# A change to a kernel

A Trainium2 kernel in Tile. Each change is traced through the code before it is run; then its result is given, and at the end why.

## The inputs

From the reference program:

~~~python
D_MODEL = 1024
BATCH = 1
SEQ = 256
DEPTH = 2
CTX_LEN = 256
GRID_W = 64
N_MIXERS = 4
Q_BLOCK = 128
ROPE_THETA = 10000.0
NORM_EPS = 1e-6
N_MOD = 9
D_FF = 2816
NEG_INF = -1e30
DA_QK_DIM = 64
DA_HEADS = D_MODEL // (2 * DA_QK_DIM)
DA_V_DIM = 2 * DA_QK_DIM
DA_QKV = 2 * DA_HEADS * 2 * DA_QK_DIM + DA_HEADS * DA_V_DIM
GA_HEAD_DIM = 128
GA_HEADS = D_MODEL // GA_HEAD_DIM
GA_KV_HEADS = 2
MLA_HEADS = 16
MLA_Q_RANK = 256
MLA_KV_RANK = 128
MLA_NOPE_DIM = 64
MLA_ROPE_DIM = 32
MLA_V_DIM = 64
SWA_HEAD_DIM = 64
SWA_HEADS = D_MODEL // SWA_HEAD_DIM
SWA_KV_HEADS = 2
WINDOW = 128
BAND = Q_BLOCK + 2 * WINDOW
DEPTH_2 = 1
HEAD_DIM = 64
DSA_GROUPS = ((128, 1), (512, 4), (2048, 16))
DSA_HEADS_PER_GROUP = 4
DSA_HEADS = DSA_HEADS_PER_GROUP * len(DSA_GROUPS)
MOBA_HEADS = 8
MOBA_BLOCK = 256
MOBA_TOPK = 3
MOBA_Q_CHUNK = 64
D_FF_2 = ((8 * D_MODEL // 3 + 127) // 128) * 128
DSA_WIDTH = DSA_HEADS * HEAD_DIM
MOBA_WIDTH = MOBA_HEADS * HEAD_DIM
EPS = 1e-6
NEG = -1e30
def setup_inputs(seed=0):
    out = dict(first_inputs(seed))
    for name, value in second_inputs(seed + 1).items():
        if name != "x":
            out[name + "_2"] = value
    return out
def setup_inputs(seed=0):
    import zlib
    import numpy as np
    out = dict(_drawn_inputs(seed))
    spreads = {}
    factors = {'da_subln': 4.321,
     'ga_q_norm': 8.0,
     'ga_k_norm': 8.0,
     'norm_ffn1_2': 8.0,
     'norm_mix_2': 8.0,
     'norm_ffn2_2': 23.447,
     'norm_final_2': 8.123}
    for name, (base, spread) in spreads.items():
        noise = np.random.default_rng([zlib.crc32(name.encode()), seed]).standard_normal(out[name].shape)
        drawn = base * np.exp(spread * noise) if base else spread * noise
        out[name] = __import__('jax').numpy.asarray(drawn.astype(out[name].dtype))
    for name, factor in factors.items():
        out[name] = (out[name] * factor).astype(out[name].dtype)
    return out
~~~

## The kernel

This version passes the check below. Parts that the changes do not touch are left out, as marked.

~~~python
from contextlib import ExitStack
import concourse.bass as bass
import concourse.tile as tile
from concourse import mybir
from concourse._compat import with_exitstack
F32 = mybir.dt.float32
F32R = mybir.dt.float32r
AF = mybir.ActivationFunctionType
ALU = mybir.AluOpType
AX = mybir.AxisListType
P = 128
D = 1024
KB = D // P
S = 256
DFF = 2816
NJ = DFF // P
EPS = 1e-6
GA_SCALE = 128.0 ** -0.5
N_RAW = 5
N_WS = 8
N_SCR = 6
N_ARENA = 37
class Split:
    def __init__(self, pool, tag, name, nblk, width, lazy=False):
        self.width = width
        self.kpu = 1024 // width
        n = -(-nblk // self.kpu)
        self.hi, self.lo = [None] * n, [None] * n
        self.new = lambda c: pool.tile([P, self.kpu, width], F32R, tag=tag, name=f"{name}_{c}")
        if not lazy:
            for u in range(n):
                self.make(u)
    def make(self, u):
        self.hi[u], self.lo[u] = self.new(f"h{u}"), self.new(f"l{u}")
    def at(self, which, k, c0=0, c1=None):
        if self.hi[k // self.kpu] is None:
            self.make(k // self.kpu)
        u = (self.hi if which == 0 else self.lo)[k // self.kpu]
        return u[:, k % self.kpu, c0:(self.width if c1 is None else c1)]
class Pair:
    def __init__(self, pool, name, nblk):
        self.u = [pool.tile([P, 2, 512], F32R, tag="u", name=f"{name}_p{u}") for u in range(nblk // 2)]
    def both(self, k):
        return self.u[k // 2][:, k % 2, :]
    def at(self, which, k, c0=0, c1=S):
        return self.both(k)[:, S * which + c0:S * which + c1]
class Rec:
    pass
class Order:
    def __init__(self):
        self.todo = []
    def add(self, due, fn):
        self.todo.append((due, len(self.todo), fn))
    def steps(self, due, steps):
        for dt, fn in steps:
            self.add(due + dt, fn)
    def issue(self):
        for _, _, fn in sorted(self.todo, key=lambda x: x[:2]):
            fn()
class Kern:
    def __init__(self, ctx, tc, a):
# ... lines 62 to 64 left out
        ep = lambda **kw: ctx.enter_context(tc.tile_pool(**kw))
# ... lines 66 to 78 left out
    def nm(self, s):
        self.n += 1
        return f"{s}{self.n}"
    def ps(self):
        return self.psp.tile([P, 512], F32, tag="ps", name=self.nm("ps"))
    def unit(self, shape, dt=F32):
        return self.ar.tile(shape, dt, tag="u", name=self.nm("u"))
    def scr(self, shape):
        return self.scrp.tile(shape, F32, tag="scr", name=self.nm("scr"))
    def small(self, n):
        return self.sm.tile([P, n], F32, tag=f"sm{n}", name=self.nm("sm"))
    def asplit(self, nblk, width, lazy=False):
        return Split(self.ar, "u", self.nm("s"), nblk, width, lazy)
    def split(self, hi, lo, src):
        self.nc.scalar.activation(hi, src, AF.Copy)
        self.nc.vector.tensor_tensor(lo, src, hi.bitcast(F32), ALU.subtract)
    def split_scaled(self, hi, lo, src, scale):
        self.nc.scalar.activation(hi, src, AF.Copy, scale=scale)
        self.nc.vector.scalar_tensor_tensor(lo, src, scale, hi.bitcast(F32), ALU.mult, ALU.subtract)
    def mm3(self, out, lhi, llo, rhi, rlo, start, stop):
        mm = self.nc.tensor.matmul
        mm(out, lhi, rhi, start=start, stop=False)
        mm(out, lhi, rlo, start=False, stop=False)
        mm(out, llo, rhi, start=False, stop=stop)
    def mm_pair(self, out, w, x, n):
        mm = self.nc.tensor.matmul
        for b in range(n - 1):
            mm(out, w(b)[0], x.both(b), start=b == 0, stop=False)
        for b in range(n):
            mm(out[:, 0:S], w(b)[1], x.at(0, b), start=False, stop=False)
        mm(out, w(n - 1)[0], x.both(n - 1), start=False, stop=True)
    def halves(self, p):
        f = self.scr([P, S])
        self.nc.scalar.activation(f, p[:, S:512], AF.Copy)
        self.nc.vector.tensor_tensor(f, f, p[:, 0:S], ALU.add)
        return f
    def wdma(self, src, shape):
        raw = self.rawp.tile(shape, F32, tag="raw", name=self.nm("raw"))
        self.nc.sync.dma_start(raw, src)
        return raw
    def wsplit(self, raw, arena=False):
        shape = raw.shape
        if arena:
            hi, lo = self.unit(shape, F32R), self.unit(shape, F32R)
        else:
            hi = self.wsp.tile(shape, F32R, tag="ws", name=self.nm("wh"))
            lo = self.wsp.tile(shape, F32R, tag="ws", name=self.nm("wl"))
        self.split(hi, lo, raw)
        return hi, lo
    def wload(self, src, shape, arena=False):
        return self.wsplit(self.wdma(src, shape), arena)
    def wdma256(self, w, c0):
        return [
            self.wdma(w[512 * x:512 * x + 512, c0:c0 + 256].rearrange("(k p) c -> p k c", p=P), [P, 4, 256])
            for x in range(2)
        ]
    def wcols(self, w, c0, nk=KB):
        return self.wload(w[:, c0:c0 + P].rearrange("(k p) c -> p k c", p=P), [P, nk, P])
    def wrows(self, w, k, arena=False):
        return self.wload(w[k * P:(k + 1) * P, :], [P, D], arena)
    def wpair(self, w, kp, c0, n=512, arena=False):
        return self.wload(
            w[kp * 256:(kp + 1) * 256, c0:c0 + n].rearrange("(k p) c -> p k c", p=P), [P, 2, n], arena
        )
    def setup(self):
        nc, a, cp = self.nc, self.a, self.cp
        self.ident = cp.tile([P, P], F32, name="ident")
        nc.sync.dma_start(self.ident, a["k_ident"])
        self.junk = cp.tile([P, 512], mybir.dt.bfloat16, name="junk")
        self.mhalf = cp.tile([P, 1], F32, name="mhalf")
# ... lines 149 to 154 left out
        self.sc = cp.tile([P, KB, 32], F32, name="sc")
# ... lines 156 to 161 left out
        self.mods = [cp.tile([P, 72, 2], F32, name=f"mods{i}") for i in range(2)]
        self.amod = [cp.tile([P, 3, 2, KB], F32, name=f"amod{i}") for i in range(2)]
        self.gmod = [cp.tile([P, 3, 2, KB], F32, name=f"gmod{i}") for i in range(2)]
        self.sel = cp.tile([P, 2, 2], F32, name="sel")
        self.ones = cp.tile([P, 2, 32], F32, name="ones")
# ... lines 167 to 171 left out
    def setup_late(self):
        nc, a, cp = self.nc, self.a, self.cp
        self.adab.append(self.cols(a["ada_b"][1].rearrange("(k p) -> k p", p=P), 72, "adab1"))
        n2 = self.scr([24, P])
        for i, nme in enumerate(("norm_ffn1_2", "norm_mix_2", "norm_ffn2_2")):
            nc.scalar.dma_start(n2[8 * i:8 * i + 8, :], a[nme].rearrange("b (k p) -> (b k) p", p=P))
        self.n2 = self.cols(None, 24, "n2c", rows=n2)
    def cols(self, src, n, name, rows=None):
        nc = self.nc
        if rows is None:
            rows = self.scr([n, P])
            nc.scalar.dma_start(rows, src)
        pt = self.ps()
        nc.tensor.transpose(pt[:, 0:n], rows, self.ident[0:n, 0:n])
        t = self.cp.tile([P, n], F32, name=name)
        nc.vector.tensor_copy(t, pt[:, 0:n])
        return t
# ... lines 189 to 236 left out
    def modulations(self, groups):
        self.pending += [x for g in groups for x in ((False, self.ada_sums(*g)), (True, self.ada_columns(*g)))]
    def fill(self, n=1, psum=True):
        while n and self.pending and (psum or not self.pending[0][0]):
            if next(self.pending[0][1], self) is self:
                self.pending.pop(0)
            else:
                n -= 1
    def mod_a(self, i, j):
        for s in range(2):
            m = 3 * j + 1
            self.nc.vector.scalar_tensor_tensor(
                self.amod[i][:, j, s, :], self.mods[i][:, m * 8:m * 8 + 8, s], 1.0,
                self.ng[:, (6 * i + 2 * j) * 8:(6 * i + 2 * j) * 8 + 8], ALU.add, ALU.mult,
            )
    def mod_g(self, i, j):
        for s in range(2):
            m = 3 * j + 2
            self.nc.vector.scalar_tensor_tensor(
                self.gmod[i][:, j, s, :], self.mods[i][:, m * 8:m * 8 + 8, s],
                1.0 if j == 1 else 0.5,
                self.ng[:, (6 * i + 2 * j + 1) * 8:(6 * i + 2 * j + 1) * 8 + 8], ALU.mult, ALU.mult,
            )
    def gate_rows(self):
        nc = self.nc
        for i, j in self.rows_due:
            pt = self.ps()
            nc.tensor.transpose(pt[0:16, 0:P], self.gmod[i][:, j, :, :].rearrange("p s k -> p (s k)"), self.ident)
            rows = self.scr([16, P])
            nc.vector.tensor_copy(rows, pt[0:16, 0:P])
            self.grow[i, j] = self.dp.tile([2, D], F32, name=f"grow{i}{j}")
            nc.sync.dma_start(self.grow[i, j].rearrange("s (k p) -> (s k) p", p=P), rows)
        self.rows_due = []
    def spread(self, row):
        g = self.unit([P, D])
        self.nc.sync.dma_start(g, row.to_broadcast([P, D]))
        return g
    def table(self, func):
        self.nc.scalar.activation(self.small(1), self.mhalf, func)
    def half_squares(self, src, ss):
        self.nc.scalar.activation(self.junk, src, AF.Square, scale=1.0 / 32, accum_out=ss)
    def rstd(self, ss):
        nc = self.nc
        v, r = self.small(1), self.small(1)
        nc.vector.scalar_tensor_tensor(v, ss[:, 0:1], EPS, ss[:, 1:2], ALU.add, ALU.add)
        nc.gpsimd.tensor_tensor(r, v, self.mhalf, ALU.pow)
        return r
    def rstd_of(self, ss, n, width):
        nc = self.nc
        v = self.small(width)
        nc.vector.tensor_scalar(v, ss, 1.0 / n, EPS, ALU.mult, ALU.add)
        r = self.small(width)
        nc.gpsimd.tensor_tensor(r, v, self.mhalf[:, 0:1].to_broadcast([P, width]), ALU.pow)
        return r
    def gated(self, h, y, g, half):
        nc = self.nc
        st = Rec()
        st.yg = []
        def products(k):
            if k == 0:
                st.ss = self.small(2)
            t = self.scr([P, 512])
            nc.vector.tensor_tensor(t, y[k], g[:, k * 512:(k + 1) * 512], ALU.mult)
            self.half_squares(y[k], st.ss[:, k:k + 1])
            st.yg.append(t)
        def stat():
            st.r = self.rstd(st.ss)
        def add():
            for k in range(2):
                sl = slice(k * 512, (k + 1) * 512)
                nc.vector.scalar_tensor_tensor(h[:, sl], st.yg[k], st.r, h[:, sl], ALU.mult, ALU.add)
        return [(-half, lambda: products(0)), (0.0, lambda: products(1)), (1.6, stat), (2.6, add)], 3.61, 0.6
    def plain(self, h, y, half, w=0.5):
        def add(k):
            sl = slice(k * 512, (k + 1) * 512)
            self.nc.vector.scalar_tensor_tensor(h[:, sl], y[k], w, h[:, sl], ALU.mult, ALU.add)
        return [(-half, lambda: add(0)), (0.0, lambda: add(1))], 0.8, half
    def begin(self, lT, nk, nt, w, tail):
        c = Rec()
        c.lT, c.nk, c.nt, c.w, c.tail = lT, nk, nt, w, tail
        c.y = [None] * nt
        c.ws = {}
        c.done = set()
        return c
    def load_rows(self, c, ks, arena=False):
        for kk in ks:
            c.ws[kk] = self.wrows(c.w, kk, arena)
    def piece(self, c, t, ks, halves=(0, 1)):
        if c.y[t] is None:
            c.y[t] = [self.ps(), self.ps()]
        for hf in halves:
            sl = slice(hf * 512, (hf + 1) * 512)
            for k in ks:
                hi, lo = c.ws[k]
                self.mm3(c.y[t][hf], c.lT.at(0, k, t * P, (t + 1) * P), c.lT.at(1, k, t * P, (t + 1) * P),
                         hi[:, sl], lo[:, sl], k == 0, k == c.nk - 1)
                c.done.add((t, k))
# ... lines 334 to 346 left out
        step = 0.216 * 6 * tail
# ... lines 348 to 359 left out
    def to_features(self, out_hi, out_lo, src, nb, scale=1.0):
        pt = self.ps().rearrange("p (b t) -> p b t", t=P)
        for b in range(nb):
            self.nc.tensor.transpose(pt[:, b, :], src[:, b * P:(b + 1) * P], self.ident)
        self.split_scaled(out_hi, out_lo, pt[:, 0:nb, :], scale)
    def transposed_probs(self, pT, p, t, nk):
        pt = self.ps().rearrange("p (b t) -> p b t", t=P)
        for b in range(nk):
            self.nc.tensor.transpose(pt[:, b, :], p[:, b * P:(b + 1) * P], self.ident)
        sl = slice(t * P, (t + 1) * P)
        self.split(pT[0][:, 0:nk, sl], pT[1][:, 0:nk, sl], pt[:, 0:nk, :])
    def pipeline(self, items, stages, lags):
        for step in range(len(items) + max(x for x in lags if x is not None)):
            for fn, lag in zip(stages, lags):
                if lag is None:
                    fn(step)
                elif 0 <= step - lag < len(items):
                    fn(items[step - lag])
class Phase:
    T = S
    def __init__(self, k):
        self.k = k
        self.nc = k.nc
        self.a = k.a
        self.nt = self.T // P
    def scale(self, s):
        raise NotImplementedError
    def bias(self, s):
        return None
    def stats(self, t, half=0.0):
        k, h = self.k, self.h[t]
        st = Rec()
        def squares(hf):
            if hf == 0:
                st.ss = k.small(2)
            k.half_squares(h[:, hf * 512:(hf + 1) * 512], st.ss[:, hf:hf + 1])
        def rstd():
            st.r = k.rstd(st.ss)
        def rows():
            self.xn[t] = k.unit([P, D])
            for hf in range(2):
                sl = slice(hf * 512, (hf + 1) * 512)
                self.nc.vector.tensor_scalar(self.xn[t][:, sl], h[:, sl], st.r, None, ALU.mult)
        return [(-half, lambda: squares(0)), (0.0, lambda: squares(1)), (1.0, rstd), (1.8, rows)], 1.85
    def turn(self, tiles, blocks):
# ... lines 405 to 411 left out
        A, B = self.scale(s), self.bias(s)
# ... lines 413 to 424 left out
        self.xT = k.asplit(KB, self.T) if self.T == 512 else Pair(k.ar, k.nm("s"), KB)
# ... lines 426 to 443 left out
    def lead(self, o, t_end):
        pass
    def columns(self, p, w, t0, t1, blocks=range(KB)):
        hi, lo = w
        for b in blocks:
            self.k.mm3(p[:, t0:t1], hi[:, b, :], lo[:, b, :],
                       self.xT.at(0, b, t0, t1), self.xT.at(1, b, t0, t1), b == 0, b == KB - 1)
    def tokens(self, pp, w, kp, tiles, n=512):
        hi, lo = w
        for t in tiles:
            for q in range(2):
                b = 2 * kp + q
                self.k.mm3(pp[t][:, 0:n], self.xT.at(0, b, t * P, (t + 1) * P), self.xT.at(1, b, t * P, (t + 1) * P),
                           hi[:, q, :], lo[:, q, :], b == 0, b == KB - 1)
class Modulated(Phase):
    def __init__(self, k, i, j):
        self.i, self.j = i, j
        super().__init__(k)
    def scale(self, s):
        return self.k.amod[self.i][:, self.j, s, :]
    def bias(self, s):
        m = 3 * self.j
        return self.k.mods[self.i][:, m * 8:m * 8 + 8, s]
    def gates(self):
        self.k.gate_rows()
        self.g = [self.k.spread(self.k.grow[self.i, self.j][s:s + 1, :]) for s in range(self.nout // 2)]
    def residual(self, t, y, half):
        return self.k.gated(self.h[t], y, self.g[t // 2], half)
class Ffn:
    def next_pair(self, q, jp):
        k = self.k
        w, c0 = (self.wg, self.wu)[q]
        self.w[q] = [k.wsplit(x) for x in k.wdma256(w, c0 + jp * 256)]
        self.p[q] = [k.ps(), k.ps()]
    def lead(self, o, t_end):
# ... lines 479 to 484 left out
        def dma(q):
            if q == 0:
                self.raw = [None, None]
            w, c0 = (self.wg, self.wu)[q]
            self.raw[q] = k.wdma256(w, c0)
        def split(q):
            self.w[q] = [k.wsplit(x) for x in self.raw[q]]
            self.p[q] = [k.ps(), k.ps()]
# ... lines 493 to 497 left out
    def lead_tokens(self, o, t_end):
        k = self.k
        self.w, self.p = [None, None], [[None, None] for _ in range(2)]
        self.tw, raw, self.tok = {}, {}, {}
        parts = [(0, 0), (0, 1), (1, 0)]
        def dma(jp, q):
            w, c0 = (self.wg, self.wu)[q]
            raw[jp, q] = k.wdma256(w, c0 + jp * 256)
        def split(jp, q):
            self.tw[jp, q] = [k.wsplit(x, arena=jp > 0) for x in raw[jp, q]]
        for n, (jp, q) in enumerate(parts):
            o.add(t_end - 18.63 + 2.57 * n, lambda jp=jp, q=q: dma(jp, q))
            o.add(t_end - 18.63 + 1 + 2.57 * n, lambda jp=jp, q=q: split(jp, q))
            for t in range(2):
                at = (self.go, self.ready[1] + 0.97 + .1)[t]
                o.add(at + 2.6 * n, lambda jp=jp, q=q, t=t: self.token_half(jp, q, t))
    def token_half(self, jp, q, t):
        if q == 0:
            self.tok[jp, t] = self.k.ps()
        p = self.tok[jp, t][:, 256 * q:256 * q + 256]
        for b in range(KB):
            hi, lo = self.tw[jp, q][b // 4]
            self.k.mm3(p, self.xT.at(0, b, t * P, (t + 1) * P), self.xT.at(1, b, t * P, (t + 1) * P),
                       hi[:, b % 4, :], lo[:, b % 4, :], b == 0, b == KB - 1)
    def token_post(self, jp, t):
        k, nc = self.k, self.nc
        p = self.tok[jp, t]
        sg, hf = k.scr([P, 256]), k.scr([P, 256])
        nc.scalar.activation(sg, p[:, 0:256], AF.Silu)
        nc.vector.tensor_tensor(hf, sg, p[:, 256:512], ALU.mult)
        def turn():
            u, b0, sl = 2 * jp // 4, 2 * jp % 4, slice(t * P, (t + 1) * P)
            k.to_features(self.hT.hi[u][:, b0:b0 + 2, sl], self.hT.lo[u][:, b0:b0 + 2, sl], hf, 2)
        return turn
    def half(self, q, c, t0, t1):
        p = self.p[q][c]
        cc = slice(c * P, (c + 1) * P)
        w = lambda b: [x[:, b % 4, cc] for x in self.w[q][b // 4]]
        if self.T == S:
            self.k.mm_pair(p, w, self.xT, KB)
            return
        for b in range(KB):
            self.k.mm3(p[:, t0:t1], *w(b), self.xT.at(0, b, t0, t1), self.xT.at(1, b, t0, t1), b == 0, b == KB - 1)
    def gate_values(self, pg):
        k, T = self.k, self.T
        x = k.halves(pg) if T == S else pg
        sg = x if T == S else k.scr([P, T])
        self.nc.scalar.activation(sg, x, AF.Silu)
        return sg
    def post(self, j, sg, pu):
        k, T = self.k, self.T
        if T == S:
            pu = k.halves(pu)
        hf = k.scr([P, T])
        self.nc.vector.tensor_tensor(hf, sg, pu, ALU.mult)
        k.split(self.hT.at(0, j), self.hT.at(1, j), hf)
    def body(self, nxt):
        k, T = self.k, self.T
# ... lines 556 to 559 left out
        if T == S:
            first = 2
            self.begun = 0
            (w, c0) = self.wu
            self.tw[1, 1] = [k.wsplit(x) for x in k.wdma256(w, c0 + 256)]
            self.next_pair(0, first)
            for t in range(2):
# ... lines 567 to 574 left out
        for jp in range(first, NJ // 2):
            t0 = self.begun if jp == 0 else 0
            pg = [None, None]
            for q in range(2):
                p = self.p[q]
                for c in range(2):
                    if t0 < T:
                        self.half(q, c, t0, T)
                    if jp:
                        k.fill(2 if q + c == 2 and jp % 2 else 1)
                    if late:
                        late.pop(0)()
# ... lines 587 to 600 left out
    def __init__(self, k, i, j, T):
        self.T = T
        super().__init__(k, i, j)
        self.nout = self.nt
        w = self.a["ffn_w_in"][i, j // 2]
        self.wg, self.wu, self.wd = (w, 0), (w, DFF), self.a["ffn_w_out"][i, j // 2]
class FirstFfn(ModFfn):
    def start(self):
        nc, k, a = self.nc, self.k, self.a
        self.begun = self.T
        self.xT = k.asplit(KB, self.T)
        self.xn = [None] * 4
        self.p = [[k.ps() for _ in range(2)] for _ in range(2)]
# ... lines 614 to 619 left out
        def dma_mod(b):
            mod.append([
                k.wdma(a["ada_w"][0, :, q * D + b * P:q * D + (b + 1) * P].rearrange("(k p) c -> p k c", p=P),
                       [P, KB, P]) for q in range(2)])
        def dma_w(x):
            w[x] = [k.wdma(src[512 * x:512 * x + 512, c0:c0 + 256].rearrange("(k p) c -> p k c", p=P), [P, 4, 256])
                    for src, c0 in (self.wg, self.wu)]
        def split_w(x):
            for q in range(2):
                self.w[q][x] = k.wsplit(w[x][q])
        def mod_products(b):
            pm = k.ps()
            for kk in range(KB):
                for q in range(2):
                    g = 32 * (2 * (kk % 2) + q)
                    nc.tensor.matmul(pm[g:g + 32, 0:P], k.sc[:, kk, :], mod[b][q][:, kk, :],
                                     start=kk < 2, stop=kk >= KB - 2)
            ms = k.scr([P, P])
            nc.scalar.activation(ms, pm[:, 0:P], AF.Copy)
            return pm, ms
        def mod_columns(b, pm, ms):
            pc = pm[:, 256:260].rearrange("p (q s) -> p q s", q=2)
            nc.tensor.matmul(pc, ms, k.sel, start=True, stop=True)
            mv = k.mods[0].rearrange("p (m k) s -> p m k s", k=KB)[:, 0:2, b, :]
            bv = k.adab[0].rearrange("p (m k) -> p m k", k=KB)[:, 0:2, b:b + 1]
            nc.vector.tensor_tensor(mv, pc, bv.to_broadcast([P, 2, 2]), ALU.add)
            nc.vector.scalar_tensor_tensor(k.amod[0][:, 0, :, b], k.mods[0][:, KB + b, :], 1.0,
                                           k.ng[:, b:b + 1].to_broadcast([P, 2]), ALU.add, ALU.mult)
        def turn_in(b):
            pt = k.ps()
            for t in range(4):
                nc.tensor.transpose(pt[:, t * P:(t + 1) * P], self.xn[t][:, b * P:(b + 1) * P], k.ident)
            return pt
        def modulate(b, pt):
            f = k.scr([P, self.T])
            for s in range(2):
                sl = slice(s * S, (s + 1) * S)
                nc.scalar.activation(f[:, sl], pt[:, sl], AF.Identity,
                                     scale=self.scale(s)[:, b:b + 1], bias=self.bias(s)[:, b:b + 1])
            hi, lo = self.xT.at(0, b), self.xT.at(1, b)
            nc.vector.tensor_copy(hi, f)
            nc.vector.tensor_tensor(lo, f, hi.bitcast(F32), ALU.subtract)
        def products(b, q):
            for c in range(2):
                hi, lo = self.w[q][b // 4]
                cc = slice(c * P, (c + 1) * P)
                k.mm3(self.p[q][c], hi[:, b % 4, cc], lo[:, b % 4, cc], self.xT.at(0, b), self.xT.at(1, b),
                      b == 0, b == KB - 1)
        dma_mod(0)
        dma_w(0)
# ... lines 670 to 676 left out
        pt = None
        for b in range(KB + 1):
            if b < KB:
                pm, ms = mod_products(b)
                nt = turn_in(b)
            if b == 0:
                split_w(0)
            if b:
                products(b - 1, 0)
            if b < KB:
                mod_columns(b, pm, ms)
                modulate(b, nt)
# ... lines 689 to 696 left out
class PlainFfn(Ffn, Phase):
    def __init__(self, k, n, wg, wu, wd):
        super().__init__(k)
        self.n = n
        self.wg, self.wu, self.wd = (wg, 0), (wu, 0), wd
    def scale(self, s):
        return self.k.n2[:, 8 * self.n:8 * self.n + 8]
    gates = None
    under = ()
    def residual(self, t, y, half):
        return self.k.plain(self.h[t], y, half)
class DiffAttention(Modulated):
    T = 512
    nout = 4
    def block(self, part, h, r):
        r.part, r.h = part, h
        r.w = self.k.wcols(self.w, part * 1024 + h * P)
        r.p = self.k.ps()
    def lead(self, o, t_end):
        self.w = self.a["da_w_in"][0]
        self.setup(o, t_end)
        self.started = []
        for n, (h, part) in enumerate(((0, 0), (0, 1), (1, 0), (1, 1))):
            r = Rec()
            self.started.append(r)
            o.add(t_end - 8 + 2.6 * n, lambda r=r, h=h, part=part: self.block(part, h, r))
            o.add(self.go + 2.6 * n, lambda r=r: self.columns(r.p, r.w, 0, S))
    def setup(self, o, t_end):
        nc, k, a = self.nc, self.k, self.a
        def consts():
# ... lines 727 to 734 left out
            self.nlam = k.cp.tile([P, 1], F32, name="nlam")
# ... lines 736 to 738 left out
            self.sub = k.cp.tile([P, 1], F32, name="subln")
            nc.sync.dma_start(self.sub, a["da_subln"].rearrange("b d -> d b"))
            nc.vector.tensor_scalar(self.sub, self.sub, 1.0 - lam_init, None, ALU.mult)
            self.onesc = k.cp.tile([P, 1], F32, name="onesc")
# ... lines 743 to 746 left out
    def rope_in(self, r):
        nc, k = self.nc, self.k
        r.dst = k.unit([P, 2, 512], F32R)
        if r.part:
            r.hi = k.unit([P, 2, 512], F32R)
            for m in range(2):
                nc.gpsimd.memset(r.hi[64 - 64 * m:128 - 64 * m, m, :].bitcast(F32), 0.0)
        r.x = k.scr([P, 512])
        nc.scalar.activation(r.x, r.p, AF.Copy)
    def parts(self, r):
        nc = self.nc
        sc = (0.125, 1.0)[r.part]
        half = (slice(0, 64), slice(64, 128))
        for m in range(2):
            p, o = half[m], half[1 - m]
            x = r.x[p, :]
            if r.part:
                nc.scalar.activation(r.hi[p, m, :], x, AF.Copy)
                nc.scalar.activation(r.dst[o, m, :], x, AF.Copy)
                nc.vector.tensor_tensor(r.dst[p, m, :], x, r.hi[p, m, :].bitcast(F32), ALU.subtract)
            else:
                nc.scalar.activation(r.dst[p, m, :], x, AF.Copy, scale=sc)
                nc.vector.scalar_tensor_tensor(r.dst[o, m, :], x, sc, r.dst[p, m, :].bitcast(F32),
                                               ALU.mult, ALU.subtract)
    def rope_out(self, r):
        nc, k = self.nc, self.k
        x = r.x[:, 0:S]
        nc.tensor.matmul(r.p[:, 0:S], self.rt[:, 2, 0:P], x, start=True, stop=True)
        f = k.scr([P, S])
        nc.vector.tensor_tensor(f, r.p[:, 0:S], self.rt[:, 1, :], ALU.mult)
        nc.gpsimd.tensor_tensor(x, x, self.rt[:, 0, :], ALU.mult)
        nc.vector.tensor_tensor(x, f, x, ALU.add)
        self.parts(r)
    def body(self, nxt):
        nc, k, a = self.nc, self.k, self.a
        h = self.h
        hd = k.dp.tile([4, P, D], F32, name="h_spill")
        for t in range(4):
            nc.sync.dma_start(hd[t], h[t])
        self.consts()
        k.table(AF.Exp)
        blocks = [[None, None] for _ in range(8)]
        for r in self.started:
            self.columns(r.p, r.w, S, 512)
            self.rope_in(r)
            blocks[r.h][r.part] = r
        v = [[k.unit([P, 2, 512], F32R) for _ in range(4)] for _ in range(2)]
        for half in range(2):
            pp = [k.ps() for _ in range(4)]
            for kp in range(4):
                self.tokens(pp, k.wpair(self.w, kp, 2048 + half * 512), kp, range(4))
                if half == 0:
                    self.rope_out(self.started[kp])
            for t in range(4):
                k.split(v[0][2 * half + t // 2][:, t % 2, :], v[1][2 * half + t // 2][:, t % 2, :], pp[t])
        self.oT = k.asplit(8, 512)
        todo = []
        late = []
        for hh in range(2, 8):
            for part in range(2):
                r = Rec()
                blocks[hh][part] = r
                def first(r=r, hh=hh, part=part):
                    self.block(part, hh, r)
                    self.columns(r.p, r.w, 0, 512, range(4))
                def second(r=r):
                    self.columns(r.p, r.w, 0, 512, range(4, KB))
                    self.rope_in(r)
                    late.append(lambda: self.rope_out(r))
                todo += [first, second]
        items = []
        for hh in range(8):
            for s in range(2):
                g = Rec()
                g.h, g.s = hh, s
                g.k0, g.nk = (0, 4) if s == 0 else (2, 2)
                for tt in range(2):
                    it = Rec()
                    it.g, it.tt = g, tt
                    items.append(it)
        def scores(it):
            g = it.g
            if it.tt == 0:
                g.den = k.small(4).rearrange("p (t m) -> p t m", m=2)
            t = 2 * g.s + it.tt
            w = g.nk * P
            q, kk, khi = blocks[g.h][0].dst, blocks[g.h][1].dst, blocks[g.h][1].hi
            e = k.unit([P, 2, 512])
            nm = k.small(2)
            den = g.den[:, it.tt, :]
            for sb in range(2):
                sc = k.ps()
                tq, tk = slice(t * P, (t + 1) * P), slice(g.k0 * P, 512)
                nc.tensor.matmul(sc[:, 0:w], q[:, sb, tq], kk[:, sb, tk], start=True, stop=False)
                nc.tensor.matmul(sc[:, 0:w], q[:, sb, tq], khi[:, sb, tk], start=False, stop=True)
                nc.vector.tensor_reduce(nm[:, sb:sb + 1], sc[:, 0:w], AX.X, ALU.max, negate=True)
                nc.scalar.activation(e[:, sb, 0:w], sc[:, 0:w], AF.Exp,
                                     bias=nm[:, sb:sb + 1], accum_out=den[:, sb:sb + 1])
            r, x = k.small(1), k.small(1)
            nc.vector.reciprocal(r, den[:, 1:2])
            nc.vector.scalar_tensor_tensor(x, den[:, 0:1], self.nlam, r, ALU.mult, ALU.mult)
            it.pm = k.scr([P, 512])
            nc.vector.scalar_tensor_tensor(it.pm[:, 0:w], e[:, 1, 0:w], x, e[:, 0, 0:w], ALU.mult, ALU.add)
        def turn(it):
            g = it.g
            if it.tt == 0:
                g.pT = [k.unit([P, 4, S], F32R) for _ in range(2)]
            k.transposed_probs(g.pT, it.pm, it.tt, g.nk)
        def values(it):
            g = it.g
            if it.tt == 0:
                return
            g.po = k.ps()
            c = (g.h % 4) * P
            for b in range(g.nk):
                kb = g.k0 + b
                vh, vl = [x[2 * (g.h // 4) + kb // 2][:, kb % 2, c:c + P] for x in v]
                k.mm3(g.po[:, 0:S], vh, vl, g.pT[0][:, b, :], g.pT[1][:, b, :], b == 0, b == g.nk - 1)
            g.sq = k.scr([P, S])
            nc.scalar.activation(g.sq, g.po[:, 0:S], AF.Square)
        def square_sums(it):
            g = it.g
            if it.tt == 0:
                return
            for tt in range(2):
                nc.tensor.matmul(g.po[:, S + tt:S + tt + 1], g.sq[:, tt * P:(tt + 1) * P], self.onesc,
                                 start=True, stop=True)
            d0 = g.den[:, :, 0]
            v, g.rs = k.small(2), k.small(2)
            nc.vector.scalar_tensor_tensor(v, d0, EPS, d0, ALU.mult, ALU.mult)
            nc.vector.tensor_tensor(v, v, g.po[:, S:S + 2], ALU.add)
            nc.gpsimd.tensor_tensor(g.rs, v, k.mhalf[:, 0:1].to_broadcast([P, 2]), ALU.pow)
        def outs(it):
            g = it.g
            if it.tt == 0:
                return
            of = k.scr([P, S])
            nc.scalar.activation(of, g.po[:, 0:S], AF.Copy, scale=self.sub)
            for tt in range(2):
                nc.tensor.transpose(g.po[:, S + tt * P:S + (tt + 1) * P],
                                    g.rs[:, tt:tt + 1].to_broadcast([P, P]), k.ident)
            nc.vector.tensor_tensor(of, of, g.po[:, S:2 * S], ALU.mult)
            c = slice(g.s * S, (g.s + 1) * S)
            k.split(self.oT.at(0, g.h)[:, c], self.oT.at(1, g.h)[:, c], of)
        def between(step):
            if late:
                late.pop(0)()
            if todo and 24 - len(todo) <= step:
                todo.pop(0)()
            if step in (4, 8, 12):
                k.fill(1)
            for fn in ahead[step]:
                fn()
        c = k.begin(self.oT, 8, 4, a["da_w_out"][0], 4)
        ahead = [[] for _ in range(48)]
        for n, kk in enumerate([24, 24, 26, 29]):
            ahead[kk].append(lambda n=n: k.load_rows(c, (n,)))
        ahead[33].append(self.gates)
        for n, kk in enumerate([28, 29, 31, 33, 34, 35]):
            ahead[kk].append(lambda n=n: k.piece(c, 3 - n // 2, (2 * (n % 2), 2 * (n % 2) + 1)))
        k.pipeline(items, (scores, between, turn, values, square_sums, outs), (0, None, *[1, 2, 3, 5]))
        k.fill(99)
        for t in range(4):
            h[t] = k.unit([P, D])
            nc.sync.dma_start(h[t], hd[t])
        nxt.h = h
        k.contract(c, self.residual, nxt)
class GroupedAttention(Modulated):
    T = 512
    nout = 2
    def lead(self, o, t_end):
        k = self.k
        self.w = self.a["ga_w_in"][0]
        self.pq = [[None] * 2 for _ in range(2)]
        self.rope_tables(o, t_end)
        def piece(kp):
            if kp == 0:
                self.pq[0] = [k.ps() for _ in range(2)]
            self.tokens(self.pq[0], self.wq[kp], kp, range(2))
        self.wq = [None] * 4
        for kp in range(4):
            def load(kp=kp):
                self.wq[kp] = k.wpair(self.w, kp, 0)
            o.add(t_end - 8 + 2.6 * kp, load)
            o.add(self.go + 2.6 * kp, lambda kp=kp: piece(kp))
    def rope_tables(self, o, t_end):
        nc, k, a = self.nc, self.k, self.a
        def load():
            self.rt = k.unit([P, 2, 2, P])
            nc.sync.dma_start(self.rt, a["k_rope128"])
            self.gn = k.unit([P, 2, P])
            nc.sync.dma_start(self.gn[:, 0, :], a["ga_q_norm"].to_broadcast([P, P]))
            nc.sync.dma_start(self.gn[:, 1, :], a["ga_k_norm"].to_broadcast([P, P]))
        def fold():
            rt, gn = self.rt, self.gn
            self.tabs = tabs = k.unit([P, 2, 2, 2, P])
            sw = lambda x: x.rearrange("p (e two) -> p e two", two=2)
            for qk in range(2):
                for t in range(2):
                    nc.vector.tensor_tensor(tabs[:, qk, t, 0, :], rt[:, t, 0, :], gn[:, qk, :], ALU.mult)
                    for par in range(2):
                        nc.vector.tensor_tensor(
                            sw(tabs[:, qk, t, 1, :])[:, :, par], sw(rt[:, t, 1, :])[:, :, par],
                            sw(gn[:, qk, :])[:, :, 1 - par], ALU.mult)
# ... lines 951 to 982 left out
    def body(self, nxt):
# ... lines 984 to 987 left out
        def q_heads(c, t):
            tok = self.heads(self.pq[c][t], t, 0, 4)
            sl = slice(t * P, (t + 1) * P)
            return lambda: k.to_features(qT.hi[c][:, :, sl], qT.lo[c][:, :, sl], tok, 4, GA_SCALE)
        def k_heads(pp, t):
            tok = self.heads(pp[t], t, 1, 2)
            sl = slice(t * P, (t + 1) * P)
            return lambda: k.to_features(kT.hi[0][:, :, sl], kT.lo[0][:, :, sl], tok, 2)
        self.fold()
        k.table(AF.Exp)
        pk = []
        wk = [k.wpair(self.w, kp, 1024, arena=kp >= 2) for kp in range(4)]
        todo = []
        for t in range(4):
            pk.append(k.ps())
            for kp in range(4):
                self.tokens(pk, wk[kp], kp, (t,))
                if kp == 2 and len(todo) > 1 or kp == 3 and todo:
                    todo.pop(0)()
            if t < 2:
                todo.append(q_heads(0, t))
            todo.append(k_heads(pk, t))
            k.split(v[0][:, t, :], v[1][:, t, :], pk[t][:, 256:512])
        self.pq[1] = [None, None]
        wq = [k.wpair(self.w, kp, 512) for kp in range(4)]
        self.pq[1][0] = k.ps()
        for kp in range(4):
            self.tokens(self.pq[1], wq[kp], kp, (0,))
            if kp in (1, 3) and todo:
                todo.pop(0)()
        while todo:
            todo.pop(0)()
        more = [[] for _ in range(32)]
        turns = {}
        def late_piece(kp):
            if kp == 0:
                self.pq[1][1] = k.ps()
                turns[0] = q_heads(1, 0)
            self.tokens(self.pq[1], wq[kp], kp, (1,))
            if kp == 3:
                turns[1] = q_heads(1, 1)
        for kp in range(4):
# ... lines 1030 to 1033 left out
        c = k.begin(oT, 8, 2, a["ga_w_out"][0], 6)
        for step, fn in zip([12, 14, 19, 20], (lambda: k.load_rows(c, (0, 1)), self.gates,
                                         lambda: k.piece(c, 0, (0, 1)), lambda: k.piece(c, 1, (0, 1)))):
            more[step].append(fn)
        items = []
        for x in range(8):
# ... lines 1040 to 1045 left out
        def scores(it):
            g, t = it.g, it.t
            sc = k.ps()
            k.mm3(sc, qT.at(0, g.x, t * P, (t + 1) * P), qT.at(1, g.x, t * P, (t + 1) * P),
                  kT.at(0, g.kv), kT.at(1, g.kv), True, True)
            nm, den, r = k.small(1), k.small(1), k.small(1)
            nc.vector.tensor_reduce(nm, sc, AX.X, ALU.max, negate=True)
# ... lines 1053 to 1057 left out
            else:
                nc.vector.tensor_scalar(it.e, it.e, r, None, ALU.mult)
        def between(step):
            for fn in more[step]:
                fn()
            if step in (4, 6, 8):
                k.fill(1)
        def turn(it):
            g = it.g
            if it.t == 0:
                g.pT = [k.unit([P, 4, S], F32R) for _ in range(2)]
            k.transposed_probs(g.pT, it.e, it.t, 4)
        def values(it):
            g = it.g
            if it.t == 0:
                return
            po = k.ps()
            for b in range(4):
                k.mm3(po[:, 0:S], v[0][:, b, g.kv * P:(g.kv + 1) * P], v[1][:, b, g.kv * P:(g.kv + 1) * P],
                      g.pT[0][:, b, :], g.pT[1][:, b, :], b == 0, b == 3)
            k.split(oT.at(0, g.x), oT.at(1, g.x), po[:, 0:S])
        k.pipeline(items, (scores, between, turn, values), (0, None, 3, 6))
        k.fill(99)
        self.h = nxt.h = self.h[0:2]
        k.contract(c, self.residual, nxt)
class HybridMixer(Phase):
    def scale(self, s):
        return self.k.n2[:, 8:16]
    def residual(self, t, y, half):
        return self.k.plain(self.h[t], y, half, 0.5)
    def project(self, c0):
        k = self.k
        p = k.ps()
        w = k.wcols(self.w, c0)
        k.mm_pair(p, lambda b: [x[:, b, :] for x in w], self.xT, KB)
        return k.halves(p)
    def lead(self, o, t_end):
        nc, k = self.nc, self.k
        self.w = self.a["w_in_2"][0]
        self.pv = [None, None]
        wv = [None] * 4
        def load_pats():
            self.pats = [k.unit([P, 2, 2, S]) for _ in range(2)]
            for x in range(2):
                nc.sync.dma_start(self.pats[x], self.a["k_pats"][:, 2 * x:2 * x + 2])
        def load(kp):
            wv[kp] = k.wpair(self.w, kp, 3328)
        def values(t, kp):
            if kp == 0:
                self.pv[t] = k.ps()
            self.tokens(self.pv, wv[kp], kp, (t,))
        for kp in range(4):
            o.add(t_end - 13 + 2.6 * kp, lambda kp=kp: load(kp))
            for t in range(2):
                at = (self.go, self.ready[1] + 0.97 + .1)[t]
                o.add(at + 1.3 * kp, lambda t=t, kp=kp: values(t, kp))
        o.add(t_end, load_pats)
    def attend(self, jobs, each):
        nc, k = self.nc, self.k
        items = []
        for oT, ob, heads in jobs:
            j = Rec()
            j.dst = (oT.at(0, ob), oT.at(1, ob))
            for hi, grp in enumerate(heads):
                hd = Rec()
                hd.j, hd.grp, hd.first, hd.last = j, grp, hi == 0, hi == len(heads) - 1
                for t in range(2):
                    it = Rec()
                    it.hd, it.t = hd, t
                    items.append(it)
        def scores(it):
            grp, t = it.hd.grp, it.t
            wd = (t + 1) * P
            it.e = e = k.unit([P, len(grp), S])
            for g, (q, kk, n, pat, slope, v) in enumerate(grp):
                sc = k.ps()
# ... lines 1134 to 1145 left out
        def turn(it):
            hd, t = it.hd, it.t
            nk = t + 1
            if t == 0:
                hd.pT = [k.unit([P, 2, 2, S], F32R) for _ in hd.grp]
            for g in range(len(hd.grp)):
                pt = k.ps().rearrange("p (b t) -> p b t", t=P)
                for b in range(nk):
                    nc.tensor.transpose(pt[:, b, :], it.e[:, g, b * P:(b + 1) * P], k.ident)
                sl = slice(t * P, (t + 1) * P)
                k.split(hd.pT[g][:, 0, 0:nk, sl], hd.pT[g][:, 1, 0:nk, sl], pt[:, 0:nk, :])
        def values(it):
            hd = it.hd
# ... lines 1159 to 1161 left out
            if hd.first:
                j.po = k.ps()
            ng = len(hd.grp)
            for g, (q, kk, n, pat, slope, v) in enumerate(hd.grp):
                p = hd.pT[g]
                k.mm3(j.po[:, 0:S], v[0][0], v[1][0], p[:, 0, 0, :], p[:, 1, 0, :], hd.first and g == 0, False)
                k.mm3(j.po[:, P:S], v[0][1], v[1][1], p[:, 0, 1, P:S], p[:, 1, 1, P:S], False,
                      hd.last and g == ng - 1)
            if hd.last:
                k.split(j.dst[0], j.dst[1], j.po[:, 0:S])
        k.pipeline(items, (scores, each, turn, values), (0, None, *[1, 2]))
    def body(self, nxt):
        nc, k, a, h = self.nc, self.k, self.a, self.h
        w = self.w
        hd = k.dp.tile([2, P, D], F32, name="h_spill2")
# ... lines 1177 to 1187 left out
        for x in vb[0] + vb[1] + va[0] + va[1]:
            nc.gpsimd.memset(x.bitcast(F32), 0.0)
        def place(pp, n, dst, head0):
            for t in range(2):
                for x in range(n // 256):
                    u = (head0 + 4 * x) // 4
                    for par in range(2):
                        src = pp[t][:, x * 256:(x + 1) * 256].rearrange(
                            "p (e two d) -> p e two d", two=2, d=64)[:, :, par, :]
                        dv = [z[u].rearrange("p (e two b) c -> p e two b c", two=2, b=2)
                              [:, :, par, t, par * 64:par * 64 + 64] for z in dst]
                        k.split(dv[0], dv[1], src)
        def values(c0, n, dst, head0):
            pp = [k.ps(), k.ps()]
            for kp in range(4):
                self.tokens(pp, k.wpair(w, kp, c0, n), kp, range(2), n)
            place(pp, n, dst, head0)
        def vt(dst, n):
            return [[z[n // 4][:, (n % 4) * 2 + b, :] for b in range(2)] for z in dst]
        def qk(dst, x, c0, is_q):
            src = self.project(c0 + x * P)
            for m in range(2):
                n = 2 * x + m
                u, b = n // 4, n % 4
                p, o = slice(64 * m, 64 * m + 64), slice(64 - 64 * m, 128 - 64 * m)
                if is_q:
                    k.split_scaled(dst[u][p, b, :], dst[u][o, b, :], src[p, :], 0.125)
                else:
                    k.split(dst[1][u][p, b, :], dst[0][u][p, b, :], src[p, :])
                    nc.scalar.activation(dst[0][u][o, b, :], src[p, :], AF.Copy)
# ... lines 1218 to 1222 left out
        todo = []
# ... lines 1224 to 1234 left out
        def up(wsrc, nk, y, x):
            hi, lo = k.wcols(wsrc, x * P, nk)
            p = k.ps()
            for b in range(nk):
                k.mm3(p[:, 0:S], hi[:, b, :], lo[:, b, :], y.at(0, b), y.at(1, b), b == 0, b == nk - 1)
            return p[:, 0:S]
        def gate(c0, x, dst):
            nc.scalar.activation(dst, self.project(c0 + x * P), AF.Tanh, scale=0.5)
        def gated_b(x):
            th = k.scr([P, S])
            gate(4864, x, th)
            nc.vector.scalar_tensor_tensor(fb[x // 4][:, x % 4, :], th, 1.0, up(a["w_up_b_2"][0], 4, yb, x),
                                           ALU.add, ALU.mult)
# ... lines 1248 to 1252 left out
        for x in range(2):
# ... lines 1254 to 1260 left out
            jobs.append((ya, x, heads))
        def each(step):
            for _ in range(2 if step == 20 else 1):
                todo.pop(0)()
# ... lines 1265 to 1269 left out
        def merge(x):
            p = k.ps()
            hi, lo = wa[x // 4]
            cc = slice(x % 4 * P, (x % 4 + 1) * P)
            for b in range(2):
                k.mm3(p[:, 0:S], hi[:, b, cc], lo[:, b, cc], ya.at(0, b), ya.at(1, b), b == 0, b == 1)
            f = k.scr([P, S])
            nc.vector.scalar_tensor_tensor(f, ta[x // 4][:, x % 4, :], 1.0, p[:, 0:S], ALU.add, ALU.mult)
            nc.vector.tensor_tensor(f, f, fb[x // 4][:, x % 4, :], ALU.add)
            k.split(mT.at(0, x), mT.at(1, x), f)
# ... lines 1280 to 1291 left out
        def load():
            self.g = k.unit([P, D])
            nc.sync.dma_start(self.g, a["norm_final_2"].rearrange("(b d) -> b d", b=1).to_broadcast([P, D]))
# ... lines 1295 to 1297 left out
            def squares(hf, t=t, st=st):
                if hf == 0:
                    st.ss = k.small(2)
                k.half_squares(self.h[t][:, hf * 512:(hf + 1) * 512], st.ss[:, hf:hf + 1])
            def store(t=t, st=st):
                r = k.rstd(st.ss)
                x = k.unit([P, D])
                for hf in range(2):
                    sl = slice(hf * 512, (hf + 1) * 512)
                    nc.vector.scalar_tensor_tensor(x[:, sl], self.h[t][:, sl], r, self.g[:, sl], ALU.mult, ALU.mult)
                    nc.sync.dma_start(a["out"][0, t * P:(t + 1) * P, sl], x[:, sl])
            end, half = done[t]
            o.steps(end, [(-half, lambda sq=squares: sq(0)), (0.0, lambda sq=squares: sq(1)), (0.8, store)])
    def body(self, nxt):
        pass
# ... lines 1313 to 1334 left out
def tile_hybrid_stack(ctx: ExitStack, tc: tile.TileContext, a: dict):
    run(Kern(ctx, tc, a))
def constants():
    import numpy as np
    f4 = np.float32
    def rope(rot, by_features=False):
        rows = S // 64
        row = np.repeat(np.arange(rows), 64).astype(f4)
        col = np.tile(np.arange(64), rows).astype(f4)
# ... lines 1344 to 1349 left out
        if by_features:
            swap = np.zeros((P, S), f4)
            swap[np.arange(P), np.arange(P) ^ 1] = 1.0
            return np.ascontiguousarray(
                np.stack([np.tile(cs.T, (2, 1)), np.tile(sn.T, (2, 1)), swap], axis=1))
# ... lines 1355 to 1368 left out
_INS = [
# ... lines 1370 to 1376 left out
def kernel(**inputs):
# ... lines 1378 to 1383 left out
    data = {name: _np.ascontiguousarray(inputs[name]) for name in _INS}
    data.update(constants())
    arrays, aps = {}, {}
    for name, arr in data.items():
        arrays[f"in_{name}_dram"] = arr
        aps[name] = nc.dram_tensor(
            f"in_{name}_dram", arr.shape, _mybir.dt.from_np(arr.dtype), kind="ExternalInput"
        ).ap()
    aps["out"] = nc.dram_tensor("out_0_dram", (1, S, D), _mybir.dt.float32, kind="ExternalOutput").ap()
# ... lines 1393 to 1397 left out
~~~

## The check

Each version is built for the chip and then run in the instruction-level simulator with its race detector on. The run must end, and the outputs must be finite and agree with the reference within bounds. A version can fail by a data race, a semaphore race, a deadlock, NaN or inf, wrong values, a read of memory that it has not written, or a refusal by the build. The simulator fills memory that was never written with NaN and refuses most reads of bytes that still belong to an earlier tile. Tile gives a tile its slot at its first write; tiles of one tag take their slots in the order in which the code first writes them, while other ready work may be reordered; a deadlock over slots is found when the kernel is built.

## Change 1, to the kernel above

~~~diff
--- before.py
+++ after.py
@@ -791,15 +791,26 @@
             self.rope_in(r)
             blocks[r.h][r.part] = r
         v = [[k.unit([P, 2, 512], F32R) for _ in range(4)] for _ in range(2)]
-        for half in range(2):
-            pp = [k.ps() for _ in range(4)]
-            for kp in range(4):
-                self.tokens(pp, k.wpair(self.w, kp, 2048 + half * 512), kp, range(4))
-                if half == 0:
-                    self.rope_out(self.started[kp])
-            for t in range(4):
-                k.split(v[0][2 * half + t // 2][:, t % 2, :], v[1][2 * half + t // 2][:, t % 2, :], pp[t])
+        pp = [k.ps() for _ in range(4)]
+        for kp in range(4):
+            self.tokens(pp, k.wpair(self.w, kp, 2048), kp, range(4))
+            self.rope_out(self.started[kp])
+        for t in range(4):
+            k.split(v[0][t // 2][:, t % 2, :], v[1][t // 2][:, t % 2, :], pp[t])
         self.oT = k.asplit(8, 512)
+        def value_piece(x, t):
+            if t == 0:
+                self.wv = [k.wsplit(raw) for raw in k.wdma256(self.w, 2560 + 256 * x)]
+            if t % 2 == 0:
+                self.pv = k.ps().rearrange("p (t c) -> p t c", t=2)
+            tt = slice(t * P, (t + 1) * P)
+            for b in range(KB):
+                hi, lo = self.wv[b // 4]
+                k.mm3(self.pv[:, t % 2, :], self.xT.at(0, b, tt.start, tt.stop), self.xT.at(1, b, tt.start, tt.stop),
+                      hi[:, b % 4, :], lo[:, b % 4, :], b == 0, b == KB - 1)
+            if t % 2:
+                c = slice(256 * x, 256 * x + 256)
+                k.split(v[0][2 + t // 2][:, :, c], v[1][2 + t // 2][:, :, c], self.pv)
         todo = []
         late = []
         for hh in range(2, 8):
@@ -814,6 +825,9 @@
                     self.rope_in(r)
                     late.append(lambda: self.rope_out(r))
                 todo += [first, second]
+        for x, t, n in ((1, 2, 24), (1, 0, 22), (0, 2, 12), (0, 0, 12)):
+            todo[n:n] = [lambda x=x, t=t: value_piece(x, t) for t in (t, t + 1)]
+        pieces = len(todo)
         items = []
         for hh in range(8):
             for s in range(2):
@@ -891,7 +905,7 @@
         def between(step):
             if late:
                 late.pop(0)()
-            if todo and 24 - len(todo) <= step:
+            while todo and 26 * (pieces - len(todo)) <= pieces * step:
                 todo.pop(0)()
             if step in (4, 8, 12):
                 k.fill(1)
~~~

### Trace

1. The hunks, in order.
   - Hunk 1 keeps only the first half of the value projection in the opening loop (columns 2048 to 2559, four `ps` tiles, `ws` pairs). It adds `value_piece(x, t)` for columns 2560+256x, using `raw`, `ws`, one `ps` tile per pair of t, and units 2 and 3 of `v` (tag `u`).
   - Hunk 2 inserts eight such pieces into `todo` and sets `pieces`.
   - Hunk 3 replaces the one-per-step pop with a rate rule, which moves `block`, `rope_in` and `late` in time.

2. Do the indices cover the removed half? The old code wrote `v[0][2 * half + t // 2][:, t % 2, :]` from columns `2048 + half * 512`. At half 1 that is unit 2 + t//2, columns from 2560. The new split writes `v[0][2 + t // 2][:, :, c]` from a [P, 2, 256] view of `self.pv`, whose middle index is t%2, with c = 256x..256x+256. t = 1 fills unit 2 with rows t = 0, 1, and t = 3 fills unit 3. x = 0 and 1 cover all 512 columns. `wdma256` gives two [P, 4, 256] tiles of 512 rows each, so `self.wv[b // 4]` with `b % 4` is feature block b. Coverage is exact.

3. Do the inserted lambdas bind as intended? In `[lambda x=x, t=t: value_piece(x, t) for t in (t, t + 1)]` the outermost iterable is evaluated in the enclosing scope, so it is (t, t+1). Defaults freeze x and t. Insertion at 24 then 22 gives old 20, 21, x1t0, x1t1, old 22, 23, x1t2, x1t3. The two insertions at 12 put x0t0..x0t3 after old 11. Final indices: old 0-11 at 0-11, x0 at 12-15, old 12-21 at 16-25, x1t0/t1 at 26-27, old 22-23 at 28-29, x1t2/t3 at 30-31. `pieces` is 32.

4. When does each piece run? The loop pops while 26n <= 32·step, so after step s the count is floor(16s/13)+1. Step 0 gives 1, step 10 gives 13, step 13 gives 17, step 22 gives 28, step 24 gives 30, step 25 gives 31, step 26 gives 32. x0 pieces run at steps 10, 11, 12, 13. x1 pieces run at 22, 22, 25, 26. The pipeline runs 37 steps, so all are popped.

5. Are `v` columns written before `values` reads them? Head h reads `2 * (g.h // 4) + kb // 2` at column `(g.h % 4) * P`. Heads 4 and 5 need x0, and head 4's first values call is item 17 at lag 2, step 19, against 13. Heads 6 and 7 need x1. Head 6's first call is item 25, step 27, and x1t3 runs in step 26. The margin is one step, but the order in code holds, so Tile sees read after write.

6. Are the head blocks ready for `scores`? Head h is scored from step 4h, before `between` of that step. Head 2 ends at index 3, step 3. Head 3 ends at index 7, step 6. Head 4 ends at index 11, step 9. Head 5 ends at index 19, step 16. Head 6 ends at index 23, step 19. Head 7 ends at index 29, step 24. Each `rope_out` follows one step later: 4, 7, 10, 17, 20, 25 against needs at 8, 12, 16, 20, 24, 28. At most one `second` falls in a step, so `late` never queues up and only one such `r.x` is live.

7. Does the shared bank of `self.pv` lose sums? The t%2 = 0 group ends (b = 7, stop) before the t%2 = 1 group starts. As the Trainium skill's PSUM page says, the starting matmul clears bits over the bank and not data, so the finished half keeps its values. The two groups are not open together, and TensorE completes matmuls in program order. The other matmuls between the halves go to other tiles, and two live tiles do not share a bank.

8. PSUM slots (the count set in the omitted `__init__`; eight banks exist). Long-held tiles are up to two `g.po`, up to two `r.p` and one `pv`, leaving three for the scores and turn tiles, each of which drains alone. Across steps 10 to 12, when x0's `pv` tiles wait, no `r.p` from `todo` is open: index 11 ran at 9 and its rope_out is popped first in step 10. Index 16 opens one only after x0t3 in step 13. x1's last `pv` is gone by 26, before `k.piece` at 28. What `ada_columns` holds over `fill` at step 12 is left out; it meets fewer open tiles than the r.p-busy steps would give.

9. `ws` has `N_WS = 8`. Can the held weights block? `self.wv` for x1 holds 4 from step 22 to 26. Index 28's `wcols` takes 2, finished by index 29 in step 24. Then `ahead[24]` loads rows 0 and 1, 4 tiles. Live at that point: 4 + 4 = 8, exactly the pool. At 26, `todo` pops x1t3 before row 2 is loaded, leaving 4 + 2 = 6. Row 3 at 29 makes 8. If row 1 had to wait for x1t3, is there a cycle? Pieces 30 and 31 open no `ws` tile and nothing reads row 1 before step 28, so other ready work passes. No cycle forms. `raw` has 5 and a piece takes 2.

10. `u` has `N_ARENA = 37`, and `xT` (8 units) now lives to step 26. At `turn` of step 25: xT 8, v 4 (units 2 and 3), oT 6 (heads 0-5), heads 6 and 7 with 6, pT 4, total 28. The old code reached the same at `scores` of step 23: xT 8, v 4, oT 6, heads 5 and 6 plus head 7's query 7, e 1, pT 2, total 28, plus the rope tables. At the new step 25, the last `rope_out` precedes `turn`, so those tables are no longer needed. At step 23 the new code has the same 28 as the old. Earlier, heads are ready sooner: at step 10 heads 2, 3, 4 hold 9, but units 2 and 3 of `v` have no slot yet, so xT 8 + v 4 + oT 2 + pT 2 + 9 = 25. The old peak is not exceeded.

11. Operands and names. `hi[:, b % 4, :]` is a [P, 256] moving operand and the output is 256 fp32 columns, within a bank. The split reads PSUM by ScalarE and VectorE with one PSUM input each and writes SBUF. `self.wv` is set at t = 0 for each x, and x1t0 follows x0t3. `self.pv` is reset at each even t. The loop's rebinding of body-level `t` and `x` reaches no later closure; the nested functions set their own or use defaults.

12. Partial writes to `v` units 2 and 3 by x1 come while heads 4 and 5 read other columns. Tile orders any overlap it sees in code order, and x1 depends on nothing that follows it, so at worst this costs time.

13. Weighing. The riskiest access is head 6's read of `v` columns 256 to 383 at step 27, closed by `while todo and 26 * (pieces - len(todo)) <= pieces * step`, which pops x1t3 at step 26. Next is the full `ws` pool at step 24, closed by index 29 freeing its pair first. The remaining doubt is slot behaviour in unseen generators. The forecast is a pass.

Verdict before the run: it passes the check (chance of passing: 87 in 100).

### Result

The version passed the check. It also gave the right result on a Trainium2 chip.

## Why change 1 passed

A near version read memory that it had not written, or went out of bounds:

~~~text
RuntimeError: Attempt to read data for sbuf tensor u1005_5380 (id: 864) accessed memory that's potentially conflicting with
  - u912_4981 (line 85, id: 795)
~~~

From that version to this one:

~~~diff
--- before.py
+++ after.py
@@ -826,6 +826,6 @@
                     late.append(lambda: self.rope_out(r))
                 todo += [first, second]
-        for x, n in ((1, 20), (0, 12)):
-            todo[n:n] = [lambda x=x, t=t: value_piece(x, t) for t in range(4)]
+        for x, t, n in ((1, 2, 24), (1, 0, 22), (0, 2, 12), (0, 0, 12)):
+            todo[n:n] = [lambda x=x, t=t: value_piece(x, t) for t in (t, t + 1)]
         pieces = len(todo)
         items = []
@@ -906,5 +906,5 @@
             if late:
                 late.pop(0)()
-            while todo and 27 * (pieces - len(todo)) <= pieces * step:
+            while todo and 26 * (pieces - len(todo)) <= pieces * step:
                 todo.pop(0)()
             if step in (4, 8, 12):
~~~

The dependency that the near version breaks is on head 7's key. `k.pipeline(items, (scores, between, turn, values, square_sums, outs), ...)` runs `scores` before `between`, so `scores` first uses head 7 in step 28. The key's `second` only queues `late.append(lambda: self.rope_out(r))`, and `late` is popped one step later. So `second` must run by step 26, to let `parts` write `r.dst` in step 27.

In the near version all four x = 1 pieces sat at 20, which put head 7's key `second` at index 31 of 32. With `27 * (pieces - len(todo)) <= pieces * step` it ran in step 27 (27·31 = 837; 32·26 = 832). Its `rope_out` followed in step 28, after `scores` had issued matmuls on `kk = ...dst`. Tile gives a slot at first write, so that read met another tile's bytes: likely u1005_5380 is this `dst`, conflicting with u912_4981. The message names no head.

Here `(1, 2, 24), (1, 0, 22)` places that `second` at index 29. With 26 it runs in step 24 and `rope_out` in step 25, three steps before `scores` first uses the key. The cost falls on x1t3, index 31, step 26, one step before head 6 first reads it in step 27. By count, either edit alone would also have closed the fault (not run). The rule comes from the code's stage order and the stated slot rule.

The trace in hindsight. The forecast was right. Step 6 decided it: head 7's key turned at step 25 against a need at 28, which is exactly the dependency the near version missed. Step 13 ranked head 6's read of `v` as riskiest; its margin is indeed smaller here, one step against three, though the near version broke on head 7's key. Step 8's bank count and its remark on `ada_columns` rested on left-out lines, as did step 10's allowance for the rope tables. The result settles those for this schedule in the check: the build found no slot deadlock. The separate chip run gave the right result too.

To carry over. When work is inserted into a list popped by a step-rate rule, compute the step at which each existing entry now runs, add the one-step delay of work it queues, and compare that with its first reader, counting which stage runs first within a step.
